# A change to a kernel

A Trainium2 kernel in raw Bass. Each change is traced through the code before it is run; then its result is given, and at the end why.

## The inputs

From the reference program:

~~~python
D_MODEL = 2048
BATCH = 1
SEQ = 256
DEPTH = 1
CHUNK = 64
EPS = 1e-6
D_LRU = 1024
LRU_BLOCKS = 16
LRU_BLOCK = D_LRU // LRU_BLOCKS
CONV_W = 4
LRU_C = 8.0
N_HEADS = 16
N_KV = 4
Q_PER_KV = N_HEADS // N_KV
HEAD_DIM = 64
D_ATTN = N_HEADS * HEAD_DIM
D_KV = N_KV * HEAD_DIM
WINDOW = 128
WIN_CHUNKS = WINDOW // CHUNK
ROT_DIM = HEAD_DIM // 4
ROPE_THETA = 500000.0
D_IN = 2 * D_LRU + D_ATTN + 2 * D_KV
D_MIX = D_LRU + D_ATTN
N_GROUPS = 4
EXPERTS_PER_GROUP = 8
N_EXPERTS = N_GROUPS * EXPERTS_PER_GROUP
TOP_K = 2
D_EXPERT = 512
D_PLE = 256
kernel_name = "hymba_rglru_swa_hiermoe_block"
F32 = jnp.float32
NEG = -1e30
_drawn_inputs = setup_inputs
def setup_inputs(seed: int = 0) -> dict:
    key = jax.random.key(seed)
    ks = iter(jax.random.split(key, 40))
    nrm = lambda shape, scale: jax.random.normal(next(ks), shape, F32) * scale
    gain = lambda shape: 1.0 + 0.02 * jax.random.normal(next(ks), shape, F32)
    a0 = jax.random.uniform(next(ks), (DEPTH, D_LRU), F32, 0.9, 0.999)
    return {
        "x": nrm((BATCH, SEQ, D_MODEL), 1.0),
        "p": nrm((DEPTH, BATCH, SEQ, D_PLE), 1.0),
        "positions": jnp.broadcast_to(jnp.arange(SEQ, dtype=jnp.int32), (BATCH, SEQ)),
        "g_mix": gain((DEPTH, D_MODEL)),
        "w_in": nrm((DEPTH, D_MODEL, D_IN), D_MODEL ** -0.5),
        "conv_w": nrm((DEPTH, CONV_W, D_LRU), CONV_W ** -0.5),
        "conv_b": nrm((DEPTH, D_LRU), 0.01),
        "w_a": nrm((DEPTH, LRU_BLOCKS, LRU_BLOCK, LRU_BLOCK), LRU_BLOCK ** -0.5),
        "b_a": nrm((DEPTH, D_LRU), 0.01),
        "w_i": nrm((DEPTH, LRU_BLOCKS, LRU_BLOCK, LRU_BLOCK), LRU_BLOCK ** -0.5),
        "b_i": nrm((DEPTH, D_LRU), 0.01),
        "lam": jnp.log(a0) - jnp.log1p(-a0),
        "g_q": gain((DEPTH, HEAD_DIM)),
        "g_k": gain((DEPTH, HEAD_DIM)),
        "sinks": nrm((DEPTH, N_HEADS), 0.5),
        "g_out_lru": gain((DEPTH, D_LRU)),
        "g_out_attn": gain((DEPTH, D_ATTN)),
        "w_out": nrm((DEPTH, D_MIX, D_MODEL), D_MIX ** -0.5),
        "g_moe": gain((DEPTH, D_MODEL)),
        "w_rg": nrm((DEPTH, D_MODEL, N_GROUPS), D_MODEL ** -0.5),
        "b_rg": nrm((DEPTH, N_GROUPS), 0.01),
        "w_re": nrm((DEPTH, D_MODEL, N_EXPERTS), D_MODEL ** -0.5),
        "b_re": nrm((DEPTH, N_EXPERTS), 0.01),
        "w1": nrm((DEPTH, N_EXPERTS, D_MODEL, D_EXPERT), D_MODEL ** -0.5),
        "w3": nrm((DEPTH, N_EXPERTS, D_MODEL, D_EXPERT), D_MODEL ** -0.5),
        "w2": nrm((DEPTH, N_EXPERTS, D_EXPERT, D_MODEL), D_EXPERT ** -0.5),
        "w_ple": nrm((DEPTH, D_PLE, D_MODEL), D_PLE ** -0.5),
        "g_ple": gain((DEPTH, D_MODEL)),
        "g_pg": gain((DEPTH, D_MODEL)),
        "w_pg": nrm((DEPTH, D_MODEL, D_MODEL), D_MODEL ** -0.5),
        "b_pg": nrm((DEPTH, D_MODEL), 0.01),
    }
def setup_inputs(seed=0):
    import zlib
    import numpy as np
    out = dict(_drawn_inputs(seed))
    spreads = {}
    factors = {'b_a': 29.883,
     'b_i': 8.0,
     'g_k': 2.997,
     'sinks': 42.88,
     'g_out_lru': 12.336,
     'g_out_attn': 11.025,
     'b_rg': 26.94,
     'b_re': 42.716,
     'g_ple': 138.18,
     'g_pg': 67.175,
     'b_pg': 136.864,
     'g_moe': 6.461}
    for name, (base, spread) in spreads.items():
        noise = np.random.default_rng([zlib.crc32(name.encode()), seed]).standard_normal(out[name].shape)
        drawn = base * np.exp(spread * noise) if base else spread * noise
        out[name] = __import__('jax').numpy.asarray(drawn.astype(out[name].dtype))
    for name, factor in factors.items():
        out[name] = (out[name] * factor).astype(out[name].dtype)
    return out
~~~

## The kernel

This version passes the check below. Parts that the changes do not touch are left out, as marked.

~~~python
import math
from contextlib import ExitStack
import numpy as np
import concourse.bass as bass
from concourse import mybir
P = 128
ALU = mybir.AluOpType
ACT = mybir.ActivationFunctionType
F32 = mybir.dt.float32
I32 = mybir.dt.int32
AX = mybir.AxisListType.X
T, D = 256, 2048
NT = T // P
KD = D // P
CHUNK = 64
EPS = 1e-6
D_LRU, CB = 1024, 8
# ... lines 18 to 23 left out
GROUPS, PER_GROUP = 4, 8
NE = GROUPS * PER_GROUP
# ... lines 26 to 29 left out
NL = GROUPS + NE
RING = 12
CH = 2048
WIN_GROUPS = (4, 5, 6, 0, 1, 2, 3)
WIN_CHUNKS = 4 * len(WIN_GROUPS)
BLOCKS_FROM = 4 * 3
WOUT_B = WIN_CHUNKS
WOUT_A = WIN_CHUNKS + 8
# ... lines 38 to 60 left out
assert ROUND_CHUNKS % RING == 0 and EXPERT_CHUNKS % RING == 0 and NL <= 36
# ... lines 62 to 67 left out
LOADS = EXPERT_CHUNKS // 2
AHEAD = 8
AHEAD_PAIRS = 3
AWAKE = 2
# ... lines 72 to 77 stand in the diff
    q, r = divmod(g, QUAD_PAIRS)
    in_quad = W13_CHUNKS * (r // 4) + USED[r % 4] if r < 16 else 4 * W13_CHUNKS + 2 * (r - 15)
    return QUAD_CHUNKS * q + in_quad
# ... lines 81 to 93 left out
def place_pieces():
# ... lines 95 to 105 left out
    for load in piece_loads():
        what, i, q, k = load
        place = min(free, key=lambda s: (free[s][0], s))
        after, uses = free[place]
# ... lines 110 to 113 left out
def build(nc, x, p, positions, g_mix, w_in, conv_w, conv_b, w_a, b_a, w_i, b_i, lam, g_q, g_k, sinks,
          g_out_lru, g_out_attn, w_out, g_moe, w_rg, b_rg, w_re, b_re, w1, w3, w2,
          w_ple, g_ple, g_pg, w_pg, b_pg, out):
    with ExitStack() as ctx:
        def sb(name, shape, dt=F32):
            return ctx.enter_context(nc.sbuf_tensor(name, shape, dt))
        def sem(name):
            return ctx.enter_context(nc.semaphore(name))
        ring = sb("ring", [P, RING, CH])
# ... lines 123 to 127 left out
        prmT = sb("prmT", [P, P])
# ... lines 129 to 137 left out
        ones_c = sb("ones_c", [P, 2])
        ss = sb("ss", [P, 8])
        rstd = sb("rstd", [P, 8])
# ... lines 141 to 147 left out
        def part(lo, n, *dims):
            v = area[:, lo:lo + n]
            if len(dims) == 2:
                return v.rearrange("p (a b) -> p a b", a=dims[0])
            if len(dims) == 3:
                return v.rearrange("p (a b c) -> p a b c", a=dims[0], b=dims[1])
            if len(dims) == 4:
                return v.rearrange("p (a b c d) -> p a b c d", a=dims[0], b=dims[1], c=dims[2])
            return v
# ... lines 157 to 159 left out
        t1 = part(4120, CB * T, CB, T)
        t2 = part(6168, CB * T, CB, T)
        gt = part(8216, CB * T, CB, T)
# ... lines 163 to 169 left out
        ysum = part(2072, T)
# ... lines 171 to 177 left out
        hs_flat = hs[:, :, :, :].rearrange("p t k m -> p (t k m)")
        hT_flat = hT[:, :, :].rearrange("p k t -> p (k t)")
# ... lines 180 to 185 left out
        yT = hs_flat[:, 2048:4096].rearrange("p (c t) -> p c t", c=CB)
# ... lines 187 to 196 left out
        before = part(14592, P)
# ... lines 198 to 200 left out
        wr = part(2048, KD * NL, KD, NL)
# ... lines 202 to 218 left out
        ahead_places = [area[:, 10496:10496 + 2 * CH], area[:, 4096:4096 + 2 * CH], hT_flat[:, 0:2 * CH]]
        places = [ring[:, slot, :] for slot in range(RING)] + [part(0, CH), hs_flat[:, 0:CH], hs_flat[:, CH:2 * CH]]
        ps = ctx.enter_context(nc.psum_tensor("ps", [P, 8, 512], F32))
# ... lines 222 to 226 left out
        wr_loaded, ple_loaded, bpg_loaded = sem("wr_loaded"), sem("ple_loaded"), sem("bpg_loaded")
        wr_ready = sem("wr_ready")
        loaded = [sem(f"loaded{s}") for s in range(RING)]
        w_ple_loaded = sem("w_ple_loaded")
        ahead_loaded = [sem(f"ahead_loaded{a}") for a in range(AHEAD_PAIRS)]
        open_loaded = [sem(f"open_loaded{s}") for s in range(PLACES)]
        chunks_used, open_used = sem("chunks_used"), sem("open_used")
        consts_ready = sem("consts_ready")
        pool_step, dve_step, act_step = sem("pool_step"), sem("dve_step"), sem("act_step")
        prm_ps, prm_ready = sem("prm_ps"), sem("prm_ready")
        ss_ready, ms_ready, rstd_ready = sem("ss_ready"), sem("ms_ready"), sem("rstd_ready")
        hs_act, hs_dve, hT_ps, hT_act, hT_dve = sem("hs_act"), sem("hs_dve"), sem("hT_ps"), sem("hT_act"), sem("hT_dve")
# ... lines 239 to 245 stand in the diff
        qT_ps, qT_ready, kT_ps, kT_ready = sem("qT_ps"), sem("qT_ready"), sem("kT_ps"), sem("kT_ready")
        scores_ps, S_ready, shifted, exp_ready = (
            sem("scores_ps"), sem("S_ready"), sem("shifted"), sem("exp_ready"))
# ... lines 249 to 256 stand in the diff
        chosen_ready, rank_ps, rounds_ready = sem("chosen_ready"), sem("rank_ps"), sem("rounds_ready")
        route_consts = sem("route_consts")
        sel_ready, gather_ps, xg_ready, h13_ready = (
# ... lines 260 to 281 left out
        w1_v = w1[0].rearrange("e (p k) f -> e p k f", k=KD)
        w3_v = w3[0].rearrange("e (p k) f -> e p k f", k=KD)
        w2_v = w2[0].rearrange("e (p k) n -> e p k n", k=4)
        def gain(j, k):
# ... lines 286 to 297 stand in the diff
            def front_chunk(c, src):
                if c >= RING:
                    sp_q.wait_ge(chunks_used, c - RING + 1)
                slot = c % RING
                sp_q.dma_start(ring4(slot), src).then_inc(loaded[slot], 16)
# ... lines 303 to 308 left out
            for c in range(16):
                part_, n, cq = c // 8, c // 2 % 4, c % 2
                rows4 = 8 * (1 - part_) + 4 * cq
                front_chunk(WOUT_B + c, w_out_v[:, rows4:rows4 + 4, 512 * n:512 * n + 512])
            def expert_load(e, p, dst, signal):
                if p < 4:
                    k = 8 * (p // 2)
                    src = (w1_v if p % 2 == 0 else w3_v)[bass.ds(e, 1), :, k:k + 8, :]
                    src = src.rearrange("a p k f -> p (a k) f")
                    dst = dst.rearrange("p (k n) -> p k n", k=8)
                else:
                    k = 2 * (p - 4)
                    src = w2_v[bass.ds(e, 1), :, k:k + 2, :].rearrange("a p k n -> p (a k) n")
                    dst = dst.rearrange("p (k n) -> p k n", k=2)
                sp_q.dma_start(dst, src).then_inc(signal, 16)
            def ring2(slot):
                return ring[:, slot:slot + 2, :].rearrange("p s n -> p (s n)")
            for p_ in range(LOADS):
                slot = slot_of(2 * p_, 0)
                sp_q.wait_ge(chunks_used, FRONT_CHUNKS + 2 * p_ + 2 - RING)
                if p_ < LOADS - 1:
# ... lines 330 to 338 stand in the diff
            sp_q.wait_ge(hs_dve, 1)
            expert_load(0, LOADS - 1, h_flat, ahead_loaded[0])
            for half in range(2):
                for p_ in (4, 5):
                    slot = slot_of(2 * p_) + half
                    sp_q.wait_ge(chunks_used, FRONT_CHUNKS + 2 * half + p_ - 3)
                    sp_q.dma_start(ring[:, slot, :], w2_v[1, :, 2 * (p_ - 4) + half, :]).then_inc(loaded[slot], 16)
            def w2_load(e):
                slot = slot_of(W13_CHUNKS)
                sp_q.dma_start(ring[:, slot:slot + 4, :], w2_v[bass.ds(e, 1), :, :, :].rearrange("a p k n -> p (a k) n")
                               ).then_inc(loaded[slot], 16)
            for p_ in range(4):
                slot = slot_of(2 * p_)
                sp_q.wait_ge(chunks_used, FRONT_CHUNKS + (USED[p_ + 2] if p_ < 3 else EXPERT_CHUNKS + USED[p_]))
                expert_load(2, p_, ring2(slot), loaded[slot])
            sp_q.wait_ge(chunks_used, FRONT_CHUNKS + 2 * EXPERT_CHUNKS)
            w2_load(2)
            sp_q.wait_ge(chunks_used, FRONT_CHUNKS + EXPERT_CHUNKS + W13_CHUNKS)
            for c in range(2):
                sp_q.dma_start(hT_flat[:, CH * c:CH * c + CH], w_ple_v[:, c, :]).then_inc(w_ple_loaded, 16)
            def experts(first, last, used):
                with sp_q.Fori(first, last) as e:
                    for p_ in range(4):
                        slot = slot_of(2 * p_)
                        sp_q.wait_ge(chunks_used, e * EXPERT_CHUNKS + (used + USED[p_] - EXPERT_CHUNKS))
                        expert_load(e, p_, ring2(slot), loaded[slot])
                    sp_q.wait_ge(chunks_used, e * EXPERT_CHUNKS + used)
# ... lines 366 to 375 left out
            for g in range(OPEN_QUADS * QUAD_PAIRS):
                q, r = divmod(g, QUAD_PAIRS)
                slot = slot_of(2 * g)
                if g < PAIRS:
                    sp_q.wait_ge(chunks_used, more * ROUND_CHUNKS
# ... lines 381 to 414 left out
        def _(pool):
# ... lines 416 to 437 left out
            for w, src in enumerate((w_a, w_i)):
                for half in range(2):
                    pool.dma_start(bd[64 * half:64 * half + 64, w, :, 64 * half:64 * half + 64],
                                   src[0, half:2 * CB:2, :, :].rearrange("c i j -> i c j")).then_inc(bd_loaded, 16)
# ... lines 442 to 445 left out
            def scale_block(c):
                pool.wait_ge(block_copied, c + 1)
                piece = xl[:, c, 3:3 + T] if c < CB else gt[:, c - CB, :]
                pool.tensor_tensor(piece, piece, r_row, ALU.mult).then_inc(in_scaled, 1)
            pool.wait_ge(r_row_ready, 1)
            for c in range(13):
                scale_block(c)
            pool.wait_ge(msBA_ready, 1)
# ... lines 454 to 463 stand in the diff
            pool.affine_select(out=before, in_=ones, compare_op=ALU.is_gt, fill=0.0, base=0,
                               pattern=[[1, P]], channel_multiplier=-1).then_inc(route_consts, 1)
            pool.iota(slot_ids[:, :].rearrange("p (e s) -> p e s", e=QUAD), [[0, QUAD], [1, SLOTS]], base=1, channel_multiplier=0,
# ... lines 467 to 471 left out
            pool.wait_ge(chunks_used, FRONT_CHUNKS + EXPERT_CHUNKS + W13_CHUNKS)
# ... lines 473 to 476 left out
            for n in range(4):
                for t in range(NT):
                    piece = pe[:, t, 512 * n:512 * n + 512]
                    pool.tensor_tensor(piece, piece, gple[:, 512 * n:512 * n + 512], ALU.mult)
            pool.wait_ge(msp_ready, 1)
            pool.tensor_tensor(r_ple[:, :], ss[:, 4:6], expo[:, 0:2], ALU.pow).then_inc(rp_ready, 1)
# ... lines 483 to 486 left out
        def _(act):
# ... lines 488 to 492 left out
            act.dma_start(gm_rows[0:KD, :], g_mix[0].rearrange("(c p) -> c p", p=P)).then_inc(gm_loaded, 16)
# ... lines 494 to 505 left out
            act.activation(hs_t[:, 0, :], h[:, 0, :], ACT.Square, accum_out=ss[:, 0:1]).then_inc(ss_ready, 1)
            rows = [(conv_w[0], 32), (conv_b, 8), (b_a, 8), (b_i, 8), (lam, 8),
                    (g_out_lru, 8), (g_out_attn, 8), (g_mix, 16), (g_pg, 16), (g_moe, 16)]
            at = 0
            for src, n in rows:
                view = src.rearrange("j (c p) -> (j c) p", p=P)
                act.dma_start(prm[at:at + n, :], view).then_inc(prm_loaded, 16)
                at += n
            act.dma_start(g_moe_pk[:, :], g_moe[0].rearrange("(p k) -> p k", k=KD)).then_inc(small_loaded, 16)
# ... lines 515 to 530 left out
            for g in range(2):
                act.wait_ge(chunks_used, 4 * (g + 1))
                for t in range(NT):
                    ins = act.activation(qk[:, t, 8 * g:8 * g + 8, :],
                                         ps[:, 2 + 2 * g + t, :].rearrange("p (h d) -> p h d", h=8), ACT.Copy,
                                         scale=rstd[:, t:t + 1])
# ... lines 537 to 614 left out
            for t in range(NT):
                act.wait_ge(yat_ready, t + 1)
                act.activation(junkB[:, t, :],
                               yat[:, t, :, :].rearrange("p h d -> p (h d)"), ACT.Square,
                               accum_out=ss[:, 6 + t:7 + t]).then_inc(ssB_ready, 1)
            act.wait_ge(yT_ps, 1)
            for c in range(4):
                act.activation(yT[:, c, :], ps[:, 4 + c // 2, T * (c % 2):T * (c % 2) + T], ACT.Copy,
                               scale=prmT[:, 72 + c:73 + c]).then_inc(yT_act, 1)
            copy_block(13)
            act.wait_ge(ssB_ready, 2)
            for c in range(CB):
                act.wait_ge(gates_ps, c + 1)
# ... lines 628 to 630 left out
            act.wait_ge(gates_ready, CB)
# ... lines 632 to 634 left out
            ins.then_inc(lru_act, 1)
            copy_block(14)
            copy_block(15)
            act.wait_ge(in_scaled, 2 * CB)
            act.activation(gt[:, :, :], gt[:, :, :], ACT.Gelu_apprx_tanh).then_inc(lru_act, 1)
            act.wait_ge(lru_dve, 1)
            act.activation(t1[:, :, :], t1[:, :, :], ACT.Sqrt).then_inc(lru_act, 1)
            act.wait_ge(lru_dve, 2)
            act.activation(t1[:, :, :], gt[:, :, :], ACT.Square).then_inc(lru_act, 1)
            act.wait_ge(msBA_ready, 2)
            act.dma_start(wr[:, :, 0:GROUPS], w_rg[0].rearrange("(k p) g -> p k g", p=P)).then_inc(wr_loaded, 16)
# ... lines 646 to 652 stand in the diff
            def scale_half(t, half):
# ... lines 654 to 675 stand in the diff
            act.wait_ge(ss1_ready, 8)
            act.wait_ge(rstd_ready, 3)
            for half in range(2):
                scale_half(1, half)
# ... lines 680 to 694 left out
            def make_h_again():
                act.wait_ge(chunks_used, FRONT_CHUNKS + EXPERT_CHUNKS)
                act.activation(h_by_k(1)[:, 8:KD, :], hs[:, 1, 8:KD, :], ACT.Copy, scale=ss[:, 7:8]).then_inc(route_exp, 1)
            def expert(n, ple=None):
                act.wait_ge(chunks_used, n * EXPERT_CHUNKS + (FRONT_CHUNKS + 8))
# ... lines 700 to 710 left out
                act.wait_ge(chunks_used, n * EXPERT_CHUNKS + (FRONT_CHUNKS + EXPERT_CHUNKS))
# ... lines 712 to 748 left out
            for i in range(PIECES):
# ... lines 750 to 753 left out
                for kk in range(2):
                    act.activation(hT_pieces[:, i % 2, kk, :], ps[:, 2, T * kk:T * kk + T], ACT.Copy,
                                   scale=gain(1, 4 * i + kk)).then_inc(turn_act, 1)
# ... lines 757 to 760 left out
            for u in range(2 * 4):
                n, t = divmod(u, NT)
                piece = z[:, t, 512 * n:512 * n + 512]
# ... lines 764 to 766 left out
        def _(dve):
# ... lines 768 to 856 left out
            def convolution(half):
                if half == 0:
                    dve.wait_ge(zeroed, 1)
                dve.wait_ge(in_scaled, 4 * (half + 1))
# ... lines 861 to 872 left out
            for t in range(NT):
# ... lines 874 to 877 left out
                dve.tensor_tensor(S[t], S[t], mx.unsqueeze(2).to_broadcast([P, HEADS, P]), ALU.subtract).then_inc(shifted, 1)
                dve.tensor_tensor(sk, sink_bc[:, :], mx, ALU.subtract).then_inc(shifted, 1)
                convolution(t)
            for t in range(NT):
# ... lines 882 to 894 left out
                for b in range(2):
                    ins = dve.tensor_tensor(yat[:, t, 8 * b:8 * b + 8, :],
                                            ps[:, 2 + b, :].rearrange("p (h d) -> p h d", h=8),
                                            den[:, 8 * b:8 * b + 8].unsqueeze(2).to_broadcast([P, 8, HD]), ALU.mult)
                ins.then_inc(yat_ready, 1)
            dve.wait_ge(yT_ps, 1)
            for c in range(4, CB):
                dve.tensor_scalar(yT[:, c, :], ps[:, 4 + c // 2, T * (c % 2):T * (c % 2) + T],
# ... lines 903 to 908 stand in the diff
            step(dve.tensor_scalar(xl_flat, t1, 1.0, None, ALU.add))
            dve.reciprocal(xl_flat, xl_flat).then_inc(lru_dve, 1)
            dve.wait_ge(lru_dve, 1)
            dve.tensor_scalar(xc, xl_flat, 2.0, -1.0, ALU.mult, ALU.add)
            dve.wait_ge(lru_act, 3)
            step(dve.scalar_tensor_tensor(out=xl_flat, in0=t1, scalar=2.0, in1=xl_flat, op0=ALU.mult, op1=ALU.mult))
            step(dve.tensor_tensor(t2, t2, xl_flat, ALU.mult))
            for c in range(CB):
                ins = dve.tensor_tensor_scan(xl_flat[:, c, :], xc[:, c, :], t2[:, c, :], 0.0, ALU.mult, ALU.add)
# ... lines 918 to 961 stand in the diff
            def wide(c, n):
                return c.unsqueeze(2).to_broadcast([P, NT, n])
            def choose(t):
                gl, el = lg[:, t, 0:GROUPS], lg[:, t, GROUPS:NL]
# ... lines 966 to 968 left out
                def at(n):
                    return rcol[:, n, t:t + 1]
                dve.wait_ge(logits_ps, t + 1)
                step(dve.scalar_tensor_tensor(out=lg[:, t, :], in0=ps[:, 4 * (1 - t), 0:NL], scalar=rstd[:, t:t + 1],
# ... lines 973 to 997 left out
            dve.wait_ge(xnT_ps, 8)
            dve.tensor_copy(hT[:, 12:KD, P:2 * P], ps[:, XN_BANKS[3], :].rearrange("p (k m) -> p k m", k=4)).then_inc(xnT_dve, 1)
# ... lines 1000 to 1011 left out
            def spread(b, q, count, bank=1, gathered=gather_ps, signal=xg_ready):
                dve.wait_ge(gathered, count + 1)
# ... lines 1014 to 1129 left out
            def add_piece(i):
                dve.wait_ge(piece_ps, OPEN_QUADS * (i + 1))
                for t in range(NT):
                    piece = h[:, t, 512 * i:512 * i + 512]
# ... lines 1134 to 1144 left out
            def add_gate(i, u):
                n, t = divmod(u, NT)
                piece = z[:, t, 512 * n:512 * n + 512]
# ... lines 1148 to 1170 left out
            for u in range(2 * 4):
                n, t = divmod(u, NT)
                piece = z[:, t, 512 * n:512 * n + 512]
# ... lines 1174 to 1181 left out
        def _(pe_):
            mm = pe_.matmul
# ... lines 1184 to 1198 left out
            def chunk(c):
                pe_.wait_ge(loaded[c % RING], 16 * (c // RING + 1))
                return ring4(c % RING)
# ... lines 1202 to 1258 left out
            def scores(t):
# ... lines 1260 to 1263 left out
                for j in range(CB):
                    for q in range(2):
# ... lines 1266 to 1268 left out
                        for two in range(2):
                            hh = 2 * j + two
                            at = P * (j % 4) + P - (hi - lo)
# ... lines 1272 to 1317 left out
            for cb in range(CB):
                for t in range(NT):
                    at = T * (cb % 2) + P * t
# ... lines 1321 to 1326 left out
            pe_.wait_ge(yT_act, 4)
            pe_.wait_ge(yT_dve, 4)
            for cb in range(CB):
                if cb >= 4:
                    pe_.wait_ge(gates_ready, cb - 3)
                for w in range(2):
                    ins = mm(ps[:, 4 + cb % 4, T * w:T * w + T], bd[:, w, cb, :], xc[:, cb, :], start=True, stop=True)
# ... lines 1334 to 1374 stand in the diff
                ins.then_inc(xnT_ps, 1)
            def logits(t, first, last):
                for k in range(first, last):
                    ins = mm(ps[:, 4 * (1 - t), 0:NL], hT[:, k, P * t:P * t + P], wr[:, k, :],
                             start=(k == 0), stop=(k == KD - 1))
                if last == KD:
                    ins.then_inc(logits_ps, 1)
            def turn_p():
                pe_.wait_ge(ple_loaded, 32)
                for cc in range(2):
                    for t in range(NT):
                        ins = pe_.transpose(ps[:, 4, T * cc + P * t:T * cc + P * t + P], pp[:, t, P * cc:P * cc + P], ident[:, :])
                ins.then_inc(pT_ps, 1)
            def ple_unit(u):
                n, t = divmod(u, NT)
                for cc in range(2):
# ... lines 1391 to 1420 stand in the diff
            pe_.wait_ge(xnT_dve, 1)
            logits(1, 12, KD)
            for _ in range(AWAKE):
                mm(ps[:, 7, :], ident[:, :], hs[:, 0, 0:4, :], start=True, stop=True)
            pe_.wait_ge(chosen_ready, 2)
            mm(ps[:, 5, NE:2 * NE], ones, route[:, 7, 0, :], start=True, stop=False)
            mm(ps[:, 5, NE:2 * NE], before, route[:, 7, 1, :], start=False, stop=True).then_inc(rank_ps, 1)
            for t in range(NT):
                ins = mm(ps[0:1, 6, 0:NE], ones[:, 0:1], route[:, 7, t, :], start=(t == 0), stop=(t == NT - 1))
            ins.then_inc(rank_ps, 1)
            def gather(b, q, bank=1, signal=gather_ps):
# ... lines 1432 to 1441 left out
            def expert_of(n0, g0, s0, quad, e, b, begins=False, ple=None, copied=0):
                n = n0 + quad * QUAD + e
                def arrived(j):
                    if begins and e == 0 and j >= EXPERT_CHUNKS - 2:
                        pe_.wait_ge(ahead_loaded[0], 32)
                        return h_flat[:, CH * (j % 2):CH * (j % 2) + CH]
                    if begins and e == 1 and j < 2 * AHEAD_PAIRS:
                        pe_.wait_ge(ahead_loaded[j // 2], 16)
                        return ahead_places[j // 2][:, CH * (j % 2):CH * (j % 2) + CH]
                    ahead = 0 if begins and e == 0 else AHEAD
                    in_load = j - W13_CHUNKS if j >= W13_CHUNKS and not (begins and e < 2) else j % 2
                    first = slot_of(j - in_load, ahead)
                    pe_.wait_ge(loaded[first], n * 16 + 16 * ((FRONT_CHUNKS - ahead + j - in_load) // RING + 1))
                    if begins and e == 1 and j in (9, 11):
                        pe_.wait_ge(loaded[first + 1], 16 * ((FRONT_CHUNKS - 2 - first) // RING + 2))
                    return ring[:, first + in_load, :]
                opens = begins and e == 0
                for kq in range(4):
# ... lines 1460 to 1463 left out
                    for kk in range(4):
                        k = 4 * kq + kk
                        for half, s in ((0, s1), (1, s3)):
# ... lines 1467 to 1469 left out
                            if kk == 3:
                                ins.then_inc(chunks_used, 1)
# ... lines 1472 to 1523 left out
            def open_expert(j, done, gathers):
# ... lines 1525 to 1531 left out
                def arrived(c):
                    return ring[:, open_loaded_pair(QUAD_PAIRS * q + 4 * e + c // 2) + c % 2, :]
# ... lines 1534 to 1696 left out
~~~

## The check

Each version is built for the chip and then run in the instruction-level simulator with its race detector on. The run must end, and the outputs must be finite and agree with the reference within bounds. A version can fail by a data race, a semaphore race, a deadlock, NaN or inf, wrong values, a read of memory that it has not written, or a refusal by the build. The simulator fills memory that was never written with NaN and refuses most reads of bytes that still belong to an earlier tile. The race detector takes semaphore waits and drains, with what follows from them, as order. Queue order serves between TensorE's matmuls and transposes, except in the row-tile case below; on another engine it does not order a compute instruction's write after an earlier compute instruction's read, whatever the distance. It also counts as data races, when nothing orders them, two engines on one PSUM bank and 32-partition quadrant, reads included; two matmuls from different row tiles of one tiling mode into one bank and quadrant; and two Pool instructions in which different Q7 cores both read or both write the same 16 partitions, the cores being counted from each operand's start partition. A wait on an engine's compute instruction covers its earlier compute instructions. Most reads of SBUF or PSUM bytes last written under another tensor's name are refused, padding included.

## Change 1, to the kernel above

~~~diff
--- before.py
+++ after.py
@@ -72,6 +72,19 @@
 PLE_STEP = {3: 0, 4: 1, 5: 2}
 USED = (3, 4, 7, 8, 10, 12)
 PAIRS = RING // 2
+PRODUCTS = 7
+STEPS = 11
+PAIRS_OF_OUT = 3
+ADDED = STEPS * PAIRS_OF_OUT
+READ_BY = (3, 2, 7, 6, 9, 10, 11)
+WHOLE_BY = {(0, 0): 2, (1, 1): 8, (0, 1): 10, (1, 0): 11}
+TURNS = ((0, 0), (0, 1), (1, 0), (1, 1), (0, 2), (0, 3), (1, 2), (1, 3))
+def turned(t, n):
+    return TURNS.index((t, n)) + 1
+def product_bank(m):
+    return (2 + m) % 8
+def pair_chunk(j):
+    return (WOUT_B, WOUT_B + 4, WOUT_A)[j]
 def slot_of(j, ahead=AHEAD):
     return (FRONT_CHUNKS - ahead + j) % RING
 def open_pair_used(g):
@@ -239,7 +252,7 @@
         qkv_ready, block_ps, block_copied = sem("qkv_ready"), sem("block_ps"), sem("block_copied")
         zeroed, xc_ready = sem("zeroed"), sem("xc_ready")
         gates_ps, gates_ready, lru_act = sem("gates_ps"), sem("gates_ready"), sem("lru_act")
-        lru_dve, yg_ready = sem("lru_dve"), sem("yg_ready")
+        lru_dve, made_pool = sem("lru_dve"), sem("made_pool")
         lam_act, lam_sum = sem("lam_act"), sem("lam_sum")
         qsq_ready, qms_ready, qr_ready, qk_ready = (
             sem("qsq_ready"), sem("qms_ready"), sem("qr_ready"), sem("qk_ready"))
@@ -249,8 +262,8 @@
         PT_ps, PT_act, PT_dve, pv_ps, yat_ready = sem("PT_ps"), sem("PT_act"), sem("PT_dve"), sem("pv_ps"), sem("yat_ready")
         yT_ps, yT_act, yT_dve = sem("yT_ps"), sem("yT_act"), sem("yT_dve")
         ssA_ps, ssB_ready, msBA_ready, rBA_ready = sem("ssA_ps"), sem("ssB_ready"), sem("msBA_ready"), sem("rBA_ready")
-        hB_ready, ss1_ready, A_ps = sem("hB_ready"), sem("ss1_ready"), sem("A_ps")
-        ysum_ready = sem("ysum_ready")
+        pieces_added, ss1_ready, products_ps = sem("pieces_added"), sem("ss1_ready"), sem("products_ps")
+        made_dve = sem("made_dve")
         xnT_ps, xnT_act, xnT_dve = sem("xnT_ps"), sem("xnT_act"), sem("xnT_dve")
         h_ready, slots_moved = sem("h_ready"), sem("slots_moved")
         logits_ps, route_shifted, route_exp = sem("logits_ps"), sem("route_shifted"), sem("route_exp")
@@ -286,12 +299,31 @@
             return prmT[:, (80, 96)[j] + k:(80, 96)[j] + k + 1]
         def h_by_k(t):
             return h[:, t, :].rearrange("p (m k) -> p k m", k=KD)
-        B_BANKS = (2, 6, 4, 0)
         X_BANKS = ((4, 5), (6, 7), (0, 1), (4, 5))
-        A_BANKS = ((3, 6, 7, 2), (4, 5, 0, 1))
+        A_BANKS = {(0, 2): 7, (0, 3): 0, (1, 2): 1, (1, 3): 5}
         XN_BANKS = (2, 3, 6, 7)
         def ring4(slot):
             return ring[:, slot, :].rearrange("p (k n) -> p k n", k=4)
+        y_sums = hs_flat[:, 0:2048].rearrange("p (w k m) -> p w k m", w=4, k=4)
+        w_sums = [part(10264, 2 * CH, 2, CH), hT_flat.rearrange("p (w n) -> p w n", w=2), part(10264, 2 * CH, 2, CH)]
+        def y_block(j, t, half):
+            return (yT if j < 2 else gt)[:, 4 * half:4 * half + 4, P * t:P * t + P]
+        def w_block(j, half, n):
+            return ring[:, (pair_chunk(j) + 2 * n + half) % RING, :]
+        def wait_piece(engine, t, n):
+            if n < 2:
+                engine.wait_ge(pieces_added, ADDED - STEPS + WHOLE_BY[t, n])
+            else:
+                engine.wait_ge(h_ready, 2 * t + n - 1)
+        def w_arrived(engine, j):
+            for half, n in ((0, 0), (0, 1), (1, 1)):
+                c = pair_chunk(j) + 2 * n + half
+                engine.wait_ge(loaded[c % RING], 16 * (c // RING + 1))
+        def w_last(engine, j):
+            c = pair_chunk(j) + 1
+            engine.wait_ge(loaded[c % RING], 16 * (c // RING + 1))
+            engine.wait_ge(products_ps, PRODUCTS * j + 2)
+            return w_block(j, 1, 0)
         block = ctx.enter_context(nc.Block())
         @block.sync
         def _(sp_q):
@@ -330,9 +362,8 @@
                     expert_load(0, p_, ring2(slot), loaded[slot])
                 else:
                     expert_load(1, AHEAD_PAIRS, ring2(slot), loaded[slot])
-                if p_ == 1:
-                    for a in range(2):
-                        expert_load(1, a, ahead_places[a], ahead_loaded[a])
+                if p_ in (1, 2):
+                    expert_load(1, 2 - p_, ahead_places[2 - p_], ahead_loaded[2 - p_])
             sp_q.wait_ge(logits_ps, NT)
             expert_load(1, 2, ahead_places[2], ahead_loaded[2])
             sp_q.wait_ge(hs_act, 3)
@@ -454,10 +485,24 @@
             pool.tensor_tensor(rstd[:, 6:8], ss[:, 6:8], expo[:, 0:2], ALU.pow).then_inc(rBA_ready, 1)
             for c in range(13, 2 * CB):
                 scale_block(c)
+            pool.wait_ge(chunks_used, WIN_CHUNKS)
+            w_arrived(pool, 1)
+            b11, b12, b22 = w_block(1, 0, 0), w_block(1, 0, 1), w_block(1, 1, 1)
+            pool.tensor_tensor(w_sums[1][:, 0, :], b22, b12, ALU.subtract).then_inc(made_pool, 1)
+            pool.wait_ge(made_pool, 1)
+            pool.tensor_tensor(b12, b12, b11, ALU.subtract).then_inc(made_pool, 1)
+            pool.wait_ge(made_pool, 2)
+            first_b21 = w_last(pool, 0)
+            pool.wait_ge(made_dve, 3)
+            pool.tensor_tensor(first_b21, first_b21, w_sums[0][:, 1, :], ALU.subtract).then_inc(made_pool, 1)
+            pool.tensor_tensor(w_sums[1][:, 1, :], b22, b12, ALU.subtract).then_inc(made_pool, 1)
             pool.wait_ge(lru_act, 4)
             for c in range(CB):
                 pool.tensor_scalar(gt[:, c, :], gt[:, c, :], prmT[:, 64 + c:65 + c], None, ALU.mult
-                                   ).then_inc(yg_ready, 1)
+                                   ).then_inc(made_pool, 1)
+            b21 = w_last(pool, 1)
+            pool.wait_ge(made_pool, 4)
+            pool.tensor_tensor(b21, b21, w_sums[1][:, 1, :], ALU.subtract).then_inc(made_pool, 1)
             pool.wait_ge(msBA_ready, 2)
             pool.tensor_tensor(rstd[:, 4:6], ss[:, 4:6], expo[:, 0:2], ALU.pow).then_inc(rBA_ready, 1)
             step(pool.memset(ones, 1.0))
@@ -646,7 +691,7 @@
             act.dma_start(wr[:, :, GROUPS:NL], w_re[0].rearrange("(k p) e -> p k e", p=P)).then_inc(wr_loaded, 16)
             act.wait_ge(small_loaded, 16 * 7)
             def squares(t, n):
-                act.wait_ge(h_ready, 4 * t + n + 1)
+                wait_piece(act, t, n)
                 act.activation(hs_t[:, t, 512 * n:512 * n + 512],
                                h[:, t, 512 * n:512 * n + 512], ACT.Square, accum_out=pieces[:, 0, t, n:n + 1]
                                ).then_inc(ss1_ready, 1)
@@ -654,22 +699,24 @@
                 act.activation(hs[:, t, 8 * half:8 * half + 8, :], h_by_k(t)[:, 8 * half:8 * half + 8, :], ACT.Copy,
                                scale=rstd[:, t:t + 1]).then_inc(hs_act, 1)
             def copy_turn(t, n):
-                act.wait_ge(xnT_ps, 4 * t + n + 1)
+                act.wait_ge(xnT_ps, turned(t, n))
                 act.activation(hT[:, 4 * n:4 * n + 4, P * t:P * t + P],
                                ps[:, XN_BANKS[n], :].rearrange("p (k m) -> p k m", k=4), ACT.Copy).then_inc(xnT_act, 1)
-            for n in range(4):
-                squares(0, n)
-            act.wait_ge(ss1_ready, 4)
+            act.wait_ge(chunks_used, WOUT_A + 4)
+            for t in range(NT):
+                for n in range(2):
+                    squares(t, n)
+            copy_turn(0, 0)
+            copy_turn(0, 1)
+            squares(0, 2)
+            copy_turn(1, 0)
+            copy_turn(1, 1)
+            squares(0, 3)
+            copy_turn(0, 2)
+            copy_turn(0, 3)
+            act.wait_ge(ss1_ready, 6)
             act.wait_ge(rstd_ready, 2)
             scale_half(0, 0)
-            copy_turn(0, 0)
-            copy_turn(0, 1)
-            squares(1, 0)
-            copy_turn(0, 2)
-            copy_turn(0, 3)
-            squares(1, 1)
-            copy_turn(1, 0)
-            copy_turn(1, 1)
             squares(1, 2)
             copy_turn(1, 2)
             squares(1, 3)
@@ -903,6 +950,57 @@
                                   prmT[:, 72 + c:73 + c], None, ALU.mult).then_inc(yT_dve, 1)
             dve.wait_ge(ssB_ready, 2)
             dve.tensor_scalar(ss[:, 6:8], ss[:, 6:8], 1.0 / (HEADS * HD), EPS, ALU.mult, ALU.add).then_inc(msBA_ready, 1)
+            def w_difference(j, which, count):
+                b11, b12, b22 = w_block(j, 0, 0), w_block(j, 0, 1), w_block(j, 1, 1)
+                dve.wait_ge(made_dve, count - 1)
+                if which == 0:
+                    w_arrived(dve, j)
+                    ins = dve.tensor_tensor(w_sums[j][:, 0, :], b22, b12, ALU.subtract)
+                elif which == 1:
+                    ins = dve.tensor_tensor(b12, b12, b11, ALU.subtract)
+                elif which == 2:
+                    ins = dve.tensor_tensor(w_sums[j][:, 1, :], b22, b12, ALU.subtract)
+                else:
+                    b21 = w_last(dve, j)
+                    ins = dve.tensor_tensor(b21, b21, w_sums[j][:, 1, :], ALU.subtract)
+                ins.then_inc(made_dve, 1)
+            def y_differences(j, count):
+                if j:
+                    dve.wait_ge(products_ps, PRODUCTS + 6)
+                low, high = [y_block(j, t, 0) for t in range(NT)], [y_block(j, t, 1) for t in range(NT)]
+                dve.tensor_tensor(y_sums[:, 0, :, :], low[1], high[1], ALU.add).then_inc(made_dve, 1)
+                dve.tensor_tensor(y_sums[:, 2, :, :], low[0], low[1], ALU.subtract).then_inc(made_dve, 1)
+                dve.wait_ge(made_dve, count + 2)
+                dve.tensor_tensor(y_sums[:, 1, :, :], y_sums[:, 0, :, :], low[0], ALU.subtract).then_inc(made_dve, 1)
+                dve.wait_ge(made_dve, count + 3)
+                dve.tensor_tensor(y_sums[:, 3, :, :], high[0], y_sums[:, 1, :, :], ALU.subtract).then_inc(made_dve, 1)
+            w_difference(0, 0, 1)
+            w_difference(0, 1, 2)
+            w_difference(0, 2, 3)
+            def add_products(j, first, last):
+                steps_ = (("h", 0, 0, 0, 0), ("h", 1, 0, 0, 1), ("U", 2, 0, 0, 0), ("h", 2, 0, 1, 3),
+                          ("h", 3, 1, 1, 0), ("h", 3, 0, 1, 4), ("U", 4, 2, 0, 3), ("h", 4, 1, 1, 7),
+                          ("h", 4, 1, 0, 7), ("h", 5, 0, 1, 6), ("h", 6, 1, 0, 9))
+                for at in range(first, last):
+                    what, i, t, n, earlier = steps_[at]
+                    dve.wait_ge(products_ps, PRODUCTS * j + i + 1)
+                    if earlier or j:
+                        dve.wait_ge(pieces_added, STEPS * j + earlier)
+                    bank = ps[:, product_bank(PRODUCTS * j + i), :]
+                    if what == "U":
+                        before_it = ps[:, product_bank(PRODUCTS * j + t), :]
+                        ins = dve.tensor_tensor(bank, before_it, bank, ALU.add)
+                    else:
+                        col = 512 * (2 * (j % 2) + n)
+                        piece = h[:, t, col:col + 512]
+                        scale = (6 if j < 2 else 4) + t
+                        ins = dve.scalar_tensor_tensor(out=piece, in0=bank, scalar=rstd[:, scale:scale + 1],
+                                                       in1=piece, op0=ALU.mult, op1=ALU.add)
+                    ins.then_inc(pieces_added, 1)
+            dve.wait_ge(yT_act, 4)
+            dve.wait_ge(yT_dve, 4)
+            dve.wait_ge(gates_ps, CB)
+            y_differences(0, 3)
             dve.wait_ge(gates_ready, CB)
             dve.tensor_tensor(t2, t2, xc, ALU.mult)
             dve.wait_ge(lru_act, 1)
@@ -918,44 +1016,45 @@
             step(ins)
             dve.wait_ge(lru_act, 2)
             dve.tensor_tensor(gt, gt, xl_flat, ALU.mult).then_inc(lru_dve, 1)
-            def add_w_out(bank, scale, t, n):
-                piece = h[:, t, 512 * n:512 * n + 512]
-                return dve.scalar_tensor_tensor(out=piece, in0=ps[:, bank, :], scalar=rstd[:, scale + t:scale + t + 1],
-                                                in1=piece, op0=ALU.mult, op1=ALU.add)
             dve.wait_ge(rBA_ready, 1)
-            for n in range(4):
-                if n == 1:
-                    dve.wait_ge(lru_act, 4)
-                    dve.tensor_reduce(ysum, t1.rearrange("p c t -> p t c"), AX, ALU.add).then_inc(ysum_ready, 1)
-                if n == 3:
-                    dve.wait_ge(ssA_ps, 1)
-                    dve.tensor_scalar(ss[:, 4:6], ps[:, 2, 0:NT], 1.0 / D_LRU, EPS, ALU.mult, ALU.add).then_inc(msBA_ready, 1)
-                dve.wait_ge(chunks_used, WOUT_B + 2 * (n + 1))
-                for t in range(NT):
-                    ins = add_w_out(B_BANKS[n] + t, 6, t, n)
-                ins.then_inc(hB_ready, 1)
+            add_products(0, 0, STEPS)
+            w_difference(2, 0, 8)
+            w_difference(2, 1, 9)
+            w_difference(2, 2, 10)
+            dve.wait_ge(lru_act, 4)
+            dve.tensor_reduce(ysum, t1.rearrange("p c t -> p t c"), AX, ALU.add).then_inc(made_dve, 1)
+            add_products(1, 0, 9)
+            dve.wait_ge(ssA_ps, 1)
+            dve.tensor_scalar(ss[:, 4:6], ps[:, 0, 0:NT], 1.0 / D_LRU, EPS, ALU.mult, ALU.add).then_inc(msBA_ready, 1)
+            add_products(1, 9, 10)
+            dve.wait_ge(made_pool, 4 + CB)
+            y_differences(2, 11)
+            add_products(1, 10, STEPS)
             dve.wait_ge(rBA_ready, 2)
-            dve.wait_ge(hB_ready, 4)
+            add_products(2, 0, 2)
+            w_difference(2, 3, 16)
+            add_products(2, 2, STEPS)
             def add_A(t, n):
                 if t == 0:
-                    dve.wait_ge(A_ps, n + 1)
+                    dve.wait_ge(products_ps, PRODUCTS * PAIRS_OF_OUT + n - 1)
                 else:
                     dve.wait_ge(chunks_used, WOUT_A + 2 * (n + 1))
-                add_w_out(A_BANKS[t][n], 4, t, n).then_inc(h_ready, 1)
+                piece = h[:, t, 512 * n:512 * n + 512]
+                dve.scalar_tensor_tensor(out=piece, in0=ps[:, A_BANKS[t, n], :], scalar=rstd[:, 4 + t:5 + t],
+                                         in1=piece, op0=ALU.mult, op1=ALU.add).then_inc(h_ready, 1)
             def root_mean(t):
-                dve.wait_ge(ss1_ready, 4 * (t + 1))
+                dve.wait_ge(ss1_ready, 6 + 2 * t)
                 step(dve.tensor_reduce(ss[:, t:t + 1], pieces[:, 0, t, :], AX, ALU.add))
                 dve.tensor_scalar(ss[:, 2 + t:3 + t], ss[:, t:t + 1], 1.0 / D, EPS, ALU.mult, ALU.add).then_inc(ms_ready, 1)
-            for n in range(4):
-                add_A(0, n)
+            dve.wait_ge(wr_loaded, 32)
+            dve.tensor_tensor(wr, wr, prmT[:, 112:112 + KD].unsqueeze(2).to_broadcast([P, KD, NL]), ALU.mult
+                              ).then_inc(wr_ready, 1)
+            dve.wait_ge(pieces_added, ADDED)
+            add_A(0, 2)
+            add_A(0, 3)
             root_mean(0)
             dve.wait_ge(rstd_ready, 2)
             dve.tensor_scalar(hs[:, 0, 8:KD, :], h_by_k(0)[:, 8:KD, :], rstd[:, 0:1], None, ALU.mult).then_inc(hs_dve, 1)
-            add_A(1, 0)
-            dve.wait_ge(wr_loaded, 32)
-            dve.tensor_tensor(wr, wr, prmT[:, 112:112 + KD].unsqueeze(2).to_broadcast([P, KD, NL]), ALU.mult
-                              ).then_inc(wr_ready, 1)
-            add_A(1, 1)
             add_A(1, 2)
             def col(n):
                 return rcol[:, n, :]
@@ -1334,41 +1433,72 @@
                 ins.then_inc(gates_ps, 1)
             block_of(14)
             block_of(15)
-            for n in range(4):
-                if n == 1:
+            def product(j, i, y, w, frees=0):
+                m = PRODUCTS * j + i
+                if 2 <= m < 6:
                     pe_.wait_ge(gates_ready, CB)
-                if n == 3:
-                    pe_.wait_ge(hB_ready, 1)
-                    pe_.wait_ge(ysum_ready, 1)
+                elif 6 <= m < 8:
+                    pe_.wait_ge(block_copied, 2 * CB)
+                elif m >= 8:
+                    j_, i_ = divmod(m - 8, PRODUCTS)
+                    pe_.wait_ge(pieces_added, STEPS * j_ + READ_BY[i_])
+                for kk in range(4):
+                    ins = mm(ps[:, product_bank(m), :], y[:, kk, :], w[:, 512 * kk:512 * kk + 512],
+                             start=(kk == 0), stop=(kk == 3))
+                    if kk == 0 and frees:
+                        ins.then_inc(chunks_used, frees)
+                ins.then_inc(products_ps, 1)
+            def arrived(j, half, n):
+                chunk(pair_chunk(j) + 2 * n + half)
+                return w_block(j, half, n)
+            def pair(j):
+                product(j, 0, y_block(j, 0, 0), arrived(j, 0, 0), 4 * (j > 0))
+                product(j, 1, y_block(j, 0, 1), arrived(j, 1, 0))
+                if j == 0:
+                    pe_.wait_ge(made_dve, 7)
+                elif j == 1:
+                    pe_.wait_ge(made_pool, 4)
+                else:
+                    pe_.wait_ge(made_dve, 15)
+                product(j, 2, y_sums[:, 1, :, :], w_sums[j][:, 1, :])
+                product(j, 3, y_sums[:, 0, :, :], arrived(j, 0, 1))
+                product(j, 4, y_sums[:, 2, :, :], w_sums[j][:, 0, :])
+                if j == 1:
+                    pe_.wait_ge(made_dve, 11)
+                    pe_.wait_ge(pieces_added, STEPS)
                     for t in range(NT):
-                        ins = mm(ps[:, 2, t:t + 1], ysum[:, P * t:P * t + P], ones_c[:, 0:1], start=True, stop=True)
+                        ins = mm(ps[:, 0, t:t + 1], ysum[:, P * t:P * t + P], ones_c[:, 0:1], start=True, stop=True)
                     ins.then_inc(ssA_ps, 1)
-                    pe_.wait_ge(block_copied, 2 * CB)
-                for cq in range(2):
-                    w = chunk(WOUT_B + 2 * n + cq)
-                    for kk in range(4):
-                        cc = 4 * cq + kk
-                        for t in range(NT):
-                            ins = mm(ps[:, B_BANKS[n] + t, :], yT[:, cc, P * t:P * t + P], w[:, kk, :],
-                                     start=(cc == 0), stop=(cc == CB - 1))
-                    ins.then_inc(chunks_used, 1)
-            def w_out_A(t, n):
+                product(j, 5, y_sums[:, 3, :, :], arrived(j, 1, 1))
+                if j == 0:
+                    pe_.wait_ge(made_pool, 3)
+                elif j == 1:
+                    pe_.wait_ge(made_pool, 5 + CB)
+                else:
+                    pe_.wait_ge(made_dve, 16)
+                product(j, 6, y_block(j, 1, 1), arrived(j, 1, 0))
+            pair(0)
+            pair(1)
+            pe_.wait_ge(msBA_ready, 2)
+            pe_.wait_ge(made_pool, 4 + CB)
+            pair(2)
+            def w_out_A(t, n, frees=0):
                 for cq in range(2):
                     w = chunk(WOUT_A + 2 * n + cq)
                     for kk in range(4):
                         cc = 4 * cq + kk
-                        if t == 0 and n == 0:
-                            pe_.wait_ge(yg_ready, cc + 1)
-                        ins = mm(ps[:, A_BANKS[t][n], :], gt[:, cc, P * t:P * t + P], w[:, kk, :],
+                        ins = mm(ps[:, A_BANKS[t, n], :], gt[:, cc, P * t:P * t + P], w[:, kk, :],
                                  start=(cc == 0), stop=(cc == CB - 1))
+                        if cc == 0 and frees:
+                            ins.then_inc(chunks_used, frees)
                     if t == NT - 1:
                         ins.then_inc(chunks_used, 1)
                 if t == 0:
-                    ins.then_inc(A_ps, 1)
+                    ins.then_inc(products_ps, 1)
             def turn_h(t, n):
-                pe_.wait_ge(h_ready, max(4, 4 * t + n + 1))
+                wait_piece(pe_, t, n)
                 if t:
-                    pe_.wait_ge(xnT_act, n + 1)
+                    pe_.wait_ge(xnT_act, turned(0, n))
                 for u in range(4):
                     k = 4 * n + u
                     ins = pe_.transpose(ps[:, XN_BANKS[n], P * u:P * u + P], h[:, t, P * k:P * k + P], ident[:, :])
@@ -1391,30 +1521,26 @@
                     ins = mm(ps[:, 4 + u % 4, :], pT[:, cc, P * t:P * t + P],
                              hT_flat[:, CH * cc + 512 * n:CH * cc + 512 * n + 512], start=(cc == 0), stop=(cc == 1))
                 ins.then_inc(ple_ps, 1)
-            for n in range(4):
-                pe_.wait_ge(hB_ready, 1 if n == 0 else 2)
-                if n == 3:
-                    pe_.wait_ge(msBA_ready, 2)
-                w_out_A(0, n)
-            for n in range(4):
-                pe_.wait_ge(hB_ready, 3 if n < 2 else 4)
-                if n == 1:
-                    turn_h(0, 0)
-                    turn_h(0, 1)
-                if n == 2:
-                    turn_h(0, 2)
-                    turn_h(0, 3)
-                if n == 3:
-                    turn_h(1, 0)
-                    turn_h(1, 1)
-                    pe_.wait_ge(xnT_act, 4)
-                    pe_.wait_ge(wr_ready, 1)
-                    logits(0, 0, KD)
-                    turn_h(1, 2)
-                w_out_A(1, n)
+            pe_.wait_ge(pieces_added, STEPS * 2)
+            w_out_A(0, 2, 4)
+            turn_h(0, 0)
+            turn_h(0, 1)
+            pe_.wait_ge(pieces_added, ADDED)
+            w_out_A(0, 3)
+            turn_h(1, 0)
+            turn_h(1, 1)
+            turn_h(0, 2)
+            turn_h(0, 3)
+            w_out_A(1, 2)
+            pe_.wait_ge(xnT_act, turned(0, 3))
+            pe_.wait_ge(wr_ready, 1)
+            logits(0, 0, KD)
+            turn_h(1, 2)
+            w_out_A(1, 3)
+            logits(1, 0, 8)
             turn_h(1, 3)
             pe_.wait_ge(xnT_act, 7)
-            logits(1, 0, 12)
+            logits(1, 8, 12)
             pe_.wait_ge(chosen_ready, 1)
             pe_.wait_ge(route_consts, 3)
             mm(ps[:, 5, 0:NE], before, route[:, 7, 0, :], start=True, stop=True).then_inc(rank_ps, 1)
~~~

### Trace

1. Hunks in order.
 - Constants: 7 products and 11 add steps per pair, tables `READ_BY` and `WHOLE_BY`, `product_bank(m) = (2 + m) % 8`.
 - Semaphores: `yg_ready`, `hB_ready`, `A_ps`, `ysum_ready` go. `made_pool`, `made_dve`, `pieces_added`, `products_ps` come.
 - Helpers: `A_BANKS` becomes a dict. `y_sums` lies in `hs_flat`, `w_sums` in `area` at 10264 and in `hT_flat`. `wait_piece`, `w_arrived`, `w_last` are new.
 - SP: the early expert loads move to `p_` 1 and 2 and swap order.
 - Pool: makes the weight differences of pair 1 and one block of pair 0.
 - ACT: squares and turn copies are reordered.
 - DVE: differences, `add_products`, fewer `add_A` calls.
 - PE: 21 block products, four plain pieces, reordered turns.

2. Is the algebra right? `y_sums` 0..3 are S1 = A21+A22, S2 = S1-A11, S3 = A11-A21, S4 = A12-S2. The weights give T3 = B22-B12, T1 = B12-B11, T2 = B22-T1, and B21-T2 = -T4. The products are A11·B11, A12·B21, S2·T2, S1·T1, S3·T3, S4·B22, A22·(-T4). The steps give C11 = P0+P1, C12 = P0+P2+P3+P5, C22 = P3+(P0+P2+P4), C21 = (P0+P2+P4)+P6. That is the Winograd form, correct in all four blocks.

3. `made_dve` counts. `w_difference(0, 0..2)` brings 1, 2, 3; `y_differences(0, 3)` brings 4 to 7; `w_difference(2, 0..2)` brings 8, 9, 10; `ysum` brings 11; `y_differences(2, 11)` brings 12 to 15; `w_difference(2, 3, 16)` brings 16. PE waits on 7, 11, 15 and 16, which agree.
 `made_pool` goes 1, 2, 3, 4, then 5..12 for the eight `gt` rows, then 13. PE waits on 4, 3, 12 and `5 + CB` = 13, which agree.

4. Does the ring accounting close? `WOUT_B` is 28 and `WOUT_A` is 36. Product 0 of pair 1 gives 4 chunks (32), product 0 of pair 2 gives 4 more (36), `w_out_A(0, 2, 4)` gives 4 (40), and the two `w_out_A(1, n)` give 2 each (44). A slot is released only after its pair's products, and those already waited for the DVE or Pool rewrites of the blocks. ACT's wait on `WOUT_A + 4` = 40 matches.

5. Could the waits form a cycle? `w_last(dve, 2)` needs `products_ps` ≥ 16, which PE reaches after products 0 and 1 of pair 2. Those need `msBA_ready` ≥ 2 and `made_pool` ≥ 12. DVE increments `msBA_ready` after `add_products(1, 0, 9)`, which needs only products 0..4 of pair 1. `ssA_ps` comes before product 5, and `y_differences(2, 11)` needs 13 products, through product 5 of pair 1. No cycle appears here.

6. Bank reuse between products. For m ≥ 8, `divmod(m - 8, 7)` names the earlier owner, m - 8, of the same bank. `READ_BY` for products 0..6 should be the last step using each bank: 0 in U at step 3; 1 at step 2; 2 at steps 3, 4 and 7; 3 at step 6; 4 at step 9; 5 at step 10; 6 at step 11. The table (3, 2, 7, 6, 9, 10, 11) agrees. Bank 0 for the `ssA` sums holds m = 6, and PE waits `pieces_added` ≥ 11 first. m = 14 returns to bank 0 after `msBA_ready` ≥ 2. This closes.

7. Operands of step "U": `dve.tensor_tensor(bank, before_it, bank, ALU.add)` has both inputs in PSUM. The Trainium skill (PSUM page) allows a VectorE instruction one tensor input from PSUM; given two, the chip reads the second as zeros and reports no error. With the second input zero, U2 loses P2 and U3 loses P4. This is an illegal operand pair. Whether the builder refuses it, or the simulator copies the zeros, is not shown by a printed line.

8. The plain pieces' banks. (0, 2) uses bank 7, last held by m = 13 and freed by `pieces_added` ≥ 22, which PE awaits. (0, 3) uses bank 0 (m = 14), after `ADDED` = 33. (1, 2) uses bank 1 (m = 15) and (1, 3) bank 5 (m = 19), both after 33. All close.

9. The turn banks are `XN_BANKS = (2, 3, 6, 7)`. Who owns banks 2 and 3 at the first turn? Pair 2 has m = 14..20 in banks 0, 1, 2, 3, 4, 5, 6. So product i = 2 of pair 2 (m = 16, (2+16) % 8 = 2) is in bank 2, and i = 3 (m = 17) in bank 3.
 `turn_h(0, 0)` runs `wait_piece(pe_, 0, 0)`, that is `pieces_added` ≥ 33 - 11 + `WHOLE_BY[0, 0]` = 24. At 24, DVE has done steps 1 and 2 of pair 2. Step 3 (U into bank 2), step 4 (h from bank 2) and step 7 (U reading bank 2) bring 25, 26 and 29.
 The transposes write `ps[:, XN_BANKS[0], ...]`, bank 2.

10. Does another wait order those transposes after step 7? PE's last waits before them: product m = 20 awaits `pieces_added` ≥ 11 + `READ_BY[5]` = 21 and `made_dve` ≥ 16; then `pe_.wait_ge(pieces_added, STEPS * 2)` is 22. `made_dve` 16 is issued between `add_products(2, 0, 2)` and `add_products(2, 2, STEPS)`, thus before step 3. In `turn_h`, `if t:` is false for t = 0, so no `xnT_act` wait applies. `chunk(...)` inside `w_out_A(0, 2, 4)` waits only on weight DMAs. Nothing covers 25 to 29.
 In time, PE has four matmuls of product 6 and eight of `w_out_A(0, 2)` before the turn, while DVE has five passes of 512 fp32 columns. They can overlap, and the detector needs only the missing order.

11. The other turns: `turn_h(0, 1)` awaits 22 + 10 = 32, past step 6 for bank 3. `turn_h(1, 0)` comes after `ADDED`, and `turned(0, 0)` frees bank 2 from ACT. `turn_h(0, 2)` and `turn_h(0, 3)` use banks 6 and 7: bank 6's m = 20 is read by 33, and bank 7's `w_out_A(0, 2)` result is read by `add_A(0, 2)`, ahead of the `h_ready` ≥ 1 and ≥ 2 that these turns await. Only the first turn is open.

12. Weighing. The unordered PE write into bank 2 against DVE's steps 3, 4 and 7 of pair 2 is certain from the printed waits on every schedule, both as a same-bank conflict and as an overwrite of a live product. The two-PSUM-input add of step 7 is the rival: a builder that enforces that rule would refuse first, and a simulator that reads zeros would give wrong values. The page describes that fault as silent, so the forecast is a data race reported at `turn_h(0, 0)`.

Verdict before the run: it fails with a data race (chance of passing: 8 in 100).

### Result

The version was refused by the build.

~~~text
AssertionError: tensor_tensor: in0 and in1 cannot both be in PSUM; an instruction reads at most one non-scalar input from PSUM (copy one to SBUF first)
  line 1820, in kernel: build(nc, **args)
  line 813, in build: @block.vector
  line 1020, in _: add_products(0, 0, STEPS)
  line 992, in add_products: ins = dve.tensor_tensor(bank, before_it, bank, ALU.add)
~~~

## Trying a fix

Step 7 found this. `add_products(0, 0, STEPS)`, line 1020 of the message, reaches the "U" add at line 992, whose `before_it` and `bank` are both PSUM. Adding every product straight into `h` needs no scratch. Steps 9 and 10 name the second slip, bank 2, mended too.

~~~diff
--- before.py
+++ after.py
@@ -74,9 +74,9 @@
 PAIRS = RING // 2
 PRODUCTS = 7
-STEPS = 11
+STEPS = 14
 PAIRS_OF_OUT = 3
 ADDED = STEPS * PAIRS_OF_OUT
-READ_BY = (3, 2, 7, 6, 9, 10, 11)
-WHOLE_BY = {(0, 0): 2, (1, 1): 8, (0, 1): 10, (1, 0): 11}
+READ_BY = (4, 5, 8, 10, 12, 13, 14)
+WHOLE_BY = {(0, 0): 5, (1, 1): 11, (0, 1): 13, (1, 0): 14}
 TURNS = ((0, 0), (0, 1), (1, 0), (1, 1), (0, 2), (0, 3), (1, 2), (1, 3))
 def turned(t, n):
@@ -979,22 +979,18 @@
             w_difference(0, 2, 3)
             def add_products(j, first, last):
-                steps_ = (("h", 0, 0, 0, 0), ("h", 1, 0, 0, 1), ("U", 2, 0, 0, 0), ("h", 2, 0, 1, 3),
-                          ("h", 3, 1, 1, 0), ("h", 3, 0, 1, 4), ("U", 4, 2, 0, 3), ("h", 4, 1, 1, 7),
-                          ("h", 4, 1, 0, 7), ("h", 5, 0, 1, 6), ("h", 6, 1, 0, 9))
+                steps_ = ((0, 0, 0, 0), (0, 0, 1, 0), (0, 1, 1, 0), (0, 1, 0, 0), (1, 0, 0, 1),
+                          (2, 0, 1, 2), (2, 1, 1, 3), (2, 1, 0, 4), (3, 1, 1, 7), (3, 0, 1, 6),
+                          (4, 1, 1, 9), (4, 1, 0, 8), (5, 0, 1, 10), (6, 1, 0, 12))
                 for at in range(first, last):
-                    what, i, t, n, earlier = steps_[at]
+                    i, t, n, earlier = steps_[at]
                     dve.wait_ge(products_ps, PRODUCTS * j + i + 1)
                     if earlier or j:
                         dve.wait_ge(pieces_added, STEPS * j + earlier)
                     bank = ps[:, product_bank(PRODUCTS * j + i), :]
-                    if what == "U":
-                        before_it = ps[:, product_bank(PRODUCTS * j + t), :]
-                        ins = dve.tensor_tensor(bank, before_it, bank, ALU.add)
-                    else:
-                        col = 512 * (2 * (j % 2) + n)
-                        piece = h[:, t, col:col + 512]
-                        scale = (6 if j < 2 else 4) + t
-                        ins = dve.scalar_tensor_tensor(out=piece, in0=bank, scalar=rstd[:, scale:scale + 1],
-                                                       in1=piece, op0=ALU.mult, op1=ALU.add)
+                    col = 512 * (2 * (j % 2) + n)
+                    piece = h[:, t, col:col + 512]
+                    scale = (6 if j < 2 else 4) + t
+                    ins = dve.scalar_tensor_tensor(out=piece, in0=bank, scalar=rstd[:, scale:scale + 1],
+                                                   in1=piece, op0=ALU.mult, op1=ALU.add)
                     ins.then_inc(pieces_added, 1)
             dve.wait_ge(yT_act, 4)
@@ -1024,15 +1020,15 @@
             dve.wait_ge(lru_act, 4)
             dve.tensor_reduce(ysum, t1.rearrange("p c t -> p t c"), AX, ALU.add).then_inc(made_dve, 1)
-            add_products(1, 0, 9)
+            add_products(1, 0, 12)
             dve.wait_ge(ssA_ps, 1)
             dve.tensor_scalar(ss[:, 4:6], ps[:, 0, 0:NT], 1.0 / D_LRU, EPS, ALU.mult, ALU.add).then_inc(msBA_ready, 1)
-            add_products(1, 9, 10)
+            add_products(1, 12, 13)
             dve.wait_ge(made_pool, 4 + CB)
             y_differences(2, 11)
-            add_products(1, 10, STEPS)
+            add_products(1, 13, STEPS)
             dve.wait_ge(rBA_ready, 2)
-            add_products(2, 0, 2)
+            add_products(2, 0, 5)
             w_difference(2, 3, 16)
-            add_products(2, 2, STEPS)
+            add_products(2, 5, STEPS)
             def add_A(t, n):
                 if t == 0:
@@ -1524,4 +1520,5 @@
             pe_.wait_ge(pieces_added, STEPS * 2)
             w_out_A(0, 2, 4)
+            pe_.wait_ge(pieces_added, STEPS * 2 + READ_BY[2])
             turn_h(0, 0)
             turn_h(0, 1)
~~~

Each add now has one PSUM input and one SBUF piece of `h`. The fourteen steps give all four blocks; `READ_BY`, `WHOLE_BY` and the split points follow the new order. Waiting for 28 + 8 = 36 puts the first turn after the last read of bank 2. The PE has already issued every product those steps need, so no cycle is added. The risk is a further fault that the build refusal hid, in reused memory or left-out lines. Chance of passing: 69 in 100.

The patched version passed the check.

The pass confirms that the build accepts the fourteen adds and that the patched program meets the bounds; it was not run on a chip. The patch cures the refusal and keeps the seven products per pair. It gives up the two shared "U" sums, so each pair takes fourteen adds into `h` in place of nine adds into `h` and two "U" adds, three more steps in all. The wait for 36 removes the open order on bank 2 by the code, but no run tested that hunk alone.

## Why change 1 failed

The rule that decides is the builder's limit on tensor inputs in PSUM, which the Trainium skill's PSUM page states too; it is checked on the operands while the kernel is built, whatever the semaphores or timing. Before the change, `add_w_out` kept it: `in0` was a bank of `ps` and `in1=piece` a slice of `h` in SBUF. The build refuses the failing version, so no program exists.

The trace in hindsight. Step 7 found the operand pair and the rule, then closed with "Whether the builder refuses it, or the simulator copies the zeros, is not shown by a printed line." Step 12 went wrong by ranking the race first because the page calls the fault silent. The printed check lists among its failures a refusal by the build. Each version is built before the simulator's race detector can see it, so an illegal operand that the builder checks is met before any race, however certain.

The race of steps 9 and 10 recounts correctly. It is likely a real second fault, but the failing version never reached the simulator and no run showed it. The patched version does not have it: `pe_.wait_ge(pieces_added, STEPS * 2 + READ_BY[2])` now stands before `turn_h(0, 0)`. The counts in steps 3 and 6 hold.

To carry over. When a change adds a VectorE instruction with two tensor inputs, check that at most one of them is in PSUM, and rank a broken operand rule that the build checks ahead of any race, since the build comes before the simulation.
